# A change to a kernel

A Trainium2 kernel in raw Bass for eight cores. Each change is traced through the code before it is run; then its result is given, and at the end why.

## The inputs

From the reference program:

~~~python
D_MODEL = 1024
BATCH = 8
SEQ = 2048
DEPTH = 2
CHUNK = 64
PLE_DIM = 256
EPS = 1e-6
HG_HEADS = 4
HG_DK = 128
HG_DV = 128
HG_WIDTH = HG_HEADS * HG_DK
CONV_WIDTH = 512
CONV_K = 31
D_FF = 2816
FFN_CONV_K = 3
COL_Q = HG_WIDTH
COL_F = HG_WIDTH
COL_I = HG_HEADS * HG_DV
COL_OG = HG_HEADS * HG_DV
COL_GLU = 2 * CONV_WIDTH
COL_GATE = 2 * D_MODEL
SPLITS = tuple(int(v) for v in np.cumsum([COL_Q, COL_F, COL_I, COL_OG, COL_GLU, D_MODEL]))
IN_COLS = COL_Q + COL_F + COL_I + COL_OG + COL_GLU + COL_GATE
kernel_name = "hybrid_hgrn2_conformer_convffn_ple"
def setup_inputs(seed: int = 0) -> dict:
    key = jax.random.key(seed)
    ks = iter(jax.random.split(key, 32))
    nrm = lambda shape, scale: jax.random.normal(next(ks), shape, jnp.float32) * scale
    gain = lambda shape: 1.0 + nrm(shape, 0.01)
    return {
        "x": nrm((BATCH, SEQ, D_MODEL), 1.0),
        "p": nrm((DEPTH, BATCH, SEQ, PLE_DIM), 1.0),
        "g_mix": gain((DEPTH, D_MODEL)),
        "w_in": nrm((DEPTH, D_MODEL, IN_COLS), D_MODEL ** -0.5),
        "hg_lb_logits": nrm((DEPTH, HG_WIDTH), 0.5),
        "hg_norm_g": gain((DEPTH, HG_DV)),
        "w_br_a": nrm((DEPTH, HG_HEADS * HG_DV, D_MODEL), (HG_HEADS * HG_DV) ** -0.5),
        "b_glu": nrm((DEPTH, COL_GLU), 0.01),
        "conv_w": nrm((DEPTH, CONV_K, CONV_WIDTH), CONV_K ** -0.5),
        "conv_b": nrm((DEPTH, CONV_WIDTH), 0.01),
        "ln_g": gain((DEPTH, CONV_WIDTH)),
        "ln_b": nrm((DEPTH, CONV_WIDTH), 0.01),
        "w_br_b": nrm((DEPTH, CONV_WIDTH, D_MODEL), CONV_WIDTH ** -0.5),
        "w_out": nrm((DEPTH, D_MODEL, D_MODEL), D_MODEL ** -0.5),
        "g_ffn": gain((DEPTH, D_MODEL)),
        "w_up": nrm((DEPTH, D_MODEL, 2 * D_FF), D_MODEL ** -0.5),
        "ffn_conv_w": nrm((DEPTH, FFN_CONV_K, 2 * D_FF), FFN_CONV_K ** -0.5),
        "ffn_conv_b": nrm((DEPTH, 2 * D_FF), 0.01),
        "w_down": nrm((DEPTH, D_FF, D_MODEL), D_FF ** -0.5),
        "g_ple": gain((DEPTH, D_MODEL)),
        "w_ple_gate": nrm((DEPTH, D_MODEL, D_MODEL), D_MODEL ** -0.5),
        "w_ple_proj": nrm((DEPTH, PLE_DIM, D_MODEL), PLE_DIM ** -0.5),
        "g_final": gain((D_MODEL,)),
    }
~~~

## The kernel

This version passes the check below. Parts that the changes do not touch are left out, as marked.

~~~python
from contextlib import ExitStack
import numpy as np
import concourse.bass as bass
import concourse.mybir as mybir
from concourse.bass_utils import run_bass_kernel_spmd
F32 = mybir.dt.float32
BF16 = mybir.dt.bfloat16
AF = mybir.ActivationFunctionType
ALU = mybir.AluOpType
D = 1024
SEQ = 2048
T = 1024
NHALF = 2
DEPTH = 2
EPS = 1e-6
DFF = 2816
PH = 4
NG = 16
NLAG = 9
TAU = T // PH
HALO = NLAG - 1
NCOL = 280
C_GMIX, C_GFFN, C_GPLE, C_GFIN, C_HGN, C_BGLU, C_CB, C_LNG, C_LNB, C_FW, C_FB, C_LG0, C_LG1 = (
    0, 8, 16, 24, 32, 33, 41, 57, 73, 89, 221, 265, 269)
NCONST = 128 + 128 + 512 + 32 + 128
ARENA = 77824
NSLOT = 5
class Tl:
    __slots__ = ("ap", "w", "r", "dsem", "dcnt", "name", "dead")
    def __init__(self, ap, name=""):
        self.ap = ap
        self.w = None
        self.r = {}
        self.dsem = None
        self.dcnt = 0
        self.name = name
        self.dead = False
class Bank:
    __slots__ = ("ap", "parts")
    def __init__(self, ap, parts):
        self.ap = ap
        self.parts = parts
def _flat(ts):
    for t in ts:
        if isinstance(t, Bank):
            for p_ in t.parts:
                yield p_
        else:
            yield t
class Prog:
    ENG = ("pe", "act", "dve", "pool", "sp")
    def __init__(self, nc, es):
        self.nc = nc
        self.es = es
        self.q = {e: [] for e in self.ENG}
        self.cnt = {e: 0 for e in self.ENG}
        self.sem = {e: es.enter_context(nc.semaphore("s_" + e)) for e in self.ENG}
        self.seen = {e: {} for e in self.ENG}
        self.nsem = 0
    def new_sem(self):
        self.nsem += 1
        return self.es.enter_context(self.nc.semaphore("d%d" % self.nsem))
    def _wait(self, eng, deps):
        for k, v in deps.items():
            if self.seen[eng].get(k, 0) >= v:
                continue
            self.seen[eng][k] = v
            sem = self.sem[k] if isinstance(k, str) else k
            self.q[eng].append(lambda e, sem=sem, v=v: e.wait_ge(sem, v))
    def _deps(self, eng, reads, writes):
        deps = {}
        def add(k, v):
            if v > deps.get(k, 0):
                deps[k] = v
# ... lines 75 to 86 left out
        return deps
    def op(self, eng, fn, reads=(), writes=(), inc=True):
        self._wait(eng, self._deps(eng, reads, writes))
        if inc:
            self.cnt[eng] += 1
            c = self.cnt[eng]
            sem = self.sem[eng]
            self.q[eng].append(lambda e, fn=fn, sem=sem: fn(e).then_inc(sem, 1))
        else:
            c = self.cnt[eng] + 1
# ... lines 97 to 100 left out
        for t in _flat(writes):
            t.w = (eng, c)
            t.r = {}
    def dma(self, eng, fn, out_t=None, in_t=None, sem_t=None):
        reads = [in_t] if in_t is not None else []
        writes = [out_t] if out_t is not None else []
        self._wait(eng, self._deps(eng, reads, writes))
        st = out_t if out_t is not None else sem_t
        if st.dsem is None:
            st.dsem = self.new_sem()
        st.dcnt += 16
        sem, v = st.dsem, st.dcnt
        self.q[eng].append(lambda e, fn=fn, sem=sem: fn(e).then_inc(sem, 16))
        if out_t is not None:
            out_t.w = (sem, v)
            out_t.r = {}
        if in_t is not None:
            in_t.r[sem] = v
    def dmas(self, fns, out_t, ins=()):
        for eng in sorted({e for e, _ in fns}):
# ... lines 121 to 124 left out
        for eng, fn in fns:
            out_t.dcnt += 16
            self.q[eng].append(lambda e, fn=fn, sem=sem: fn(e).then_inc(sem, 16))
        out_t.w = (sem, out_t.dcnt)
        out_t.r = {}
# ... lines 130 to 134 left out
        def _(e):
            for f in q["pe"]:
                f(e)
        @block.scalar
        def _(e):
            for f in q["act"]:
                f(e)
        @block.vector
        def _(e):
            for f in q["dve"]:
                f(e)
        @block.gpsimd
        def _(e):
            for f in q["pool"]:
                f(e)
        @block.sync
        def _(e):
            for f in q["sp"]:
                f(e)
def build_nc(n_layers=DEPTH):
    nc = bass.Bass("TRN2", target_bir_lowering=False)
    dr = {}
    def din(name, shape):
        dr[name] = nc.dram_tensor(name, list(shape), F32, kind="ExternalInput").ap()
        return dr[name]
    xT = din("xT", [D, SEQ])
    pT = din("pT", [DEPTH, 256, SEQ])
    cvec_d = din("cvec", [DEPTH, 128, NCOL])
    const_d = din("consts", [128, NCONST])
    cwv_d = din("cwv", [DEPTH, 128, NG * NLAG * PH])
    w_in = din("w_in", [DEPTH, D, 5120])
    w_br_a = din("w_br_a", [DEPTH, 512, D])
    w_br_b = din("w_br_b", [DEPTH, 512, D])
    w_out = din("w_out", [DEPTH, D, D])
    w_up = din("w_up", [DEPTH, D, 2 * DFF])
    w_down = din("w_down", [DEPTH, DFF, D])
    w_pg = din("w_ple_gate", [DEPTH, D, D])
    w_pp = din("w_ple_proj", [DEPTH, 256, D])
    scr_u = [nc.dram_tensor("scr_u%d" % i, [128, T], BF16, kind="Internal").ap() for i in range(4)]
    scr_n = nc.dram_tensor("scr_n", [4, 128, T], BF16, kind="Internal").ap()
    outT = nc.dram_tensor("outT", [D, SEQ], F32, kind="ExternalOutput").ap()
    with ExitStack() as es:
        x_sb = es.enter_context(nc.sbuf_tensor("x_sb", [128, 8, SEQ], F32))
        h_sb = es.enter_context(nc.sbuf_tensor("h_sb", [128, 8, T], BF16))
        ws_sb = es.enter_context(nc.sbuf_tensor("ws_sb", [128, NSLOT, 4096], BF16))
        ar = es.enter_context(nc.sbuf_tensor("arena", [128, ARENA // 2], BF16))
        cv_sb = es.enter_context(nc.sbuf_tensor("cv_sb", [128, DEPTH, NCOL], F32))
        ident_sb = es.enter_context(nc.sbuf_tensor("ident", [128, 128], BF16))
        ones_sb = es.enter_context(nc.sbuf_tensor("ones", [128, 128], BF16))
        mask_sb = es.enter_context(nc.sbuf_tensor("mask", [128, 128], F32))
        smask_sb = es.enter_context(nc.sbuf_tensor("smask", [128, 512], F32))
        S32_sb = es.enter_context(nc.sbuf_tensor("S32", [128, 512], F32))
        uhalo_sb = es.enter_context(nc.sbuf_tensor("uhalo", [128, NG, HALO], BF16))
        cwv_sb = es.enter_context(nc.sbuf_tensor("cwv_sb", [128, DEPTH, NG, NLAG * PH], BF16))
        i32_sb = es.enter_context(nc.sbuf_tensor("i32", [128, 32], BF16))
        ones4_sb = es.enter_context(nc.sbuf_tensor("ones4", [128, 128], BF16))
        stash_sb = es.enter_context(nc.sbuf_tensor("stash", [128, 44, 2], BF16))
        lb_sb = es.enter_context(nc.sbuf_tensor("lb", [128, 4, 4], F32))
        lbc_sb = es.enter_context(nc.sbuf_tensor("lbc", [128, 2, 4], F32))
        hsm_sb = es.enter_context(nc.sbuf_tensor("hsm", [128, 3, 32], F32))
        lbs_sb = es.enter_context(nc.sbuf_tensor("lbs", [128, 2, 2, 4], F32))
        pss = [es.enter_context(nc.psum_tensor("ps%d" % i, [128, 1024], F32)) for i in range(4)]
        P = Prog(nc, es)
        block = es.enter_context(nc.Block())
        xt = [[[Tl(x_sb[:, kc, hf * T + t_ * 512:hf * T + (t_ + 1) * 512], "x%d_%d_%d" % (kc, hf, t_)) for t_ in range(2)]
               for hf in range(NHALF)] for kc in range(8)]
        xs = [[Bank(x_sb[:, kc, hf * T:(hf + 1) * T], xt[kc][hf]) for hf in range(NHALF)] for kc in range(8)]
        h = [[Tl(h_sb[:, kc, t_ * 512:(t_ + 1) * 512], "h%d_%d" % (kc, t_)) for t_ in range(2)] for kc in range(8)]
        slots = [Tl(ws_sb[:, i, :], "slot%d" % i) for i in range(NSLOT)]
        cv = [Tl(cv_sb[:, l, :], "cv%d" % l) for l in range(DEPTH)]
        ident = Tl(ident_sb[:], "ident")
        ones = Tl(ones_sb[:], "ones")
        mask = Tl(mask_sb[:], "mask")
        smask = Tl(smask_sb[:], "smask")
        S32 = Tl(S32_sb[:], "S32")
        uhalo = Tl(uhalo_sb[:], "uhalo")
        su_t = [Tl(scr_u[i], "scr_u%d" % i) for i in range(4)]
        sn_t = [Tl(scr_n[i], "scr_n%d" % i) for i in range(4)]
        cwv = [Tl(cwv_sb[:, l], "cwv%d" % l) for l in range(DEPTH)]
        i32 = Tl(i32_sb[:], "i32")
        ones4 = Tl(ones4_sb[:], "ones4")
        stash = Tl(stash_sb[:], "stash")
        lbt = Tl(lb_sb[:], "lb")
        lbc = Tl(lbc_sb[:], "lbc")
        elc = Tl(hsm_sb[:, 0, :], "elc")
        emc = Tl(hsm_sb[:, 1, :], "emc")
        mm_ = Tl(hsm_sb[:, 2, :], "m")
        lbs = Tl(lbs_sb[:], "lbs")
        bank_t = [Tl(pss[i // 2][:, (i % 2) * 512:(i % 2 + 1) * 512], "bank%d" % i) for i in range(8)]
        bank1 = [Bank(t.ap, (t,)) for t in bank_t]
        bank2 = [Bank(pss[k][:, :], (bank_t[2 * k], bank_t[2 * k + 1])) for k in range(4)]
        ring = {"one": list(range(8)), "two": [0, 1, 2, 3], "i1": 0, "i2": 0}
        def set_banks(one, two):
            ring["one"], ring["two"], ring["i1"], ring["i2"] = list(one), list(two), 0, 0
        def ps():
            t = bank1[ring["one"][ring["i1"] % len(ring["one"])]]
            ring["i1"] += 1
            return t
        def ps2():
            t = bank2[ring["two"][ring["i2"] % len(ring["two"])]]
            ring["i2"] += 1
            return t
        live = []
        def AR(off, nbytes, dtype=BF16, name=""):
            assert off % 4 == 0 and nbytes % 4 == 0 and off + nbytes <= ARENA, (name, off, nbytes)
            v = ar[:, off // 2:(off + nbytes) // 2]
            if dtype == F32:
                v = v.bitcast(F32)
            t = Tl(v, name)
            keep = []
            for (o, e_, old) in live:
                if o < off + nbytes and off < e_:
                    old.dead = True
                    for k, val in old.r.items():
                        if t.r.get(k, 0) < val:
                            t.r[k] = val
                    if old.w:
                        k, val = old.w
                        if t.r.get(k, 0) < val:
                            t.r[k] = val
                else:
                    keep.append((o, e_, old))
            live[:] = keep
            live.append((off, off + nbytes, t))
            return t
        def mm(out_t, out_ap, l_t, l_ap, r_t, r_ap, start, stop, inc):
            P.op("pe", lambda e: e.matmul(out_ap, l_ap, r_ap, start=start, stop=stop),
                 reads=[l_t, r_t], writes=[out_t], inc=inc)
        def act(out_t, out_ap, in_t, in_ap, func, bias=None, scale=None, rd=()):
            kw = {}
            if bias is not None:
                kw["bias"] = bias
            if scale is not None:
                kw["scale"] = scale
            P.op("act", lambda e: e.activation(out=out_ap, in_=in_ap, func=func, **kw),
                 reads=[in_t] + list(rd), writes=[out_t])
        def tt(out_t, out_ap, a_t, a_ap, b_t, b_ap, op, eng="dve"):
            P.op(eng, lambda e: e.tensor_tensor(out=out_ap, in0=a_ap, in1=b_ap, op=op),
                 reads=[a_t, b_t], writes=[out_t])
        def stt(out_t, out_ap, a_t, a_ap, scalar, b_t, b_ap, op0, op1, rd=()):
            P.op("dve", lambda e: e.scalar_tensor_tensor(out=out_ap, in0=a_ap, scalar=scalar, in1=b_ap, op0=op0, op1=op1),
                 reads=[a_t, b_t] + list(rd), writes=[out_t])
        def ts(out_t, out_ap, a_t, a_ap, s1, s2, op0, op1=None, rd=(), eng="dve"):
            if op1 is None:
                P.op(eng, lambda e: e.tensor_scalar(out=out_ap, in0=a_ap, scalar1=s1, scalar2=None, op0=op0),
                     reads=[a_t] + list(rd), writes=[out_t])
            else:
                P.op(eng, lambda e: e.tensor_scalar(out=out_ap, in0=a_ap, scalar1=s1, scalar2=s2, op0=op0, op1=op1),
                     reads=[a_t] + list(rd), writes=[out_t])
        def cp(out_t, out_ap, in_t, in_ap, eng="dve"):
            P.op(eng, lambda e: e.tensor_copy(out=out_ap, in_=in_ap), reads=[in_t], writes=[out_t])
        def mset(t, ap, val, eng="dve"):
            P.op(eng, lambda e: e.memset(ap, val), writes=[t])
        blocks = []
        wstate = {"emitted": 0, "released": -1}
        def wadd(fns):
            blocks.append(fns)
            return len(blocks) - 1
        def w_emit_upto(n):
            while wstate["emitted"] < min(n + 1, len(blocks)):
                i = wstate["emitted"]
                st = slots[i % NSLOT]
                P.dmas([("pool", lambda e, fn=fn, st=st: fn(e, st.ap)) for fn in blocks[i]], st)
                wstate["emitted"] += 1
        def wtile(i):
            assert i < wstate["emitted"], (i, wstate)
            assert i > wstate["released"]
            return slots[i % NSLOT]
        def wrel(i):
            assert i == wstate["released"] + 1, (i, wstate)
            wstate["released"] = i
            w_emit_upto(i + NSLOT)
        def blk_k(src, l, k, c0, ncol):
            def fn(e, sap):
                return e.dma_start(out=sap[:, 0:k * ncol].rearrange("p (k n) -> p k n", k=k),
                                   in_=src[l, :, c0:c0 + ncol].rearrange("(k p) n -> p k n", p=128))
            return fn
        def blk_br(l, c0):
            def fa(e, sap):
                return e.dma_start(out=sap[:, 0:2048].rearrange("p (k n) -> p k n", k=4),
                                   in_=w_br_a[l, :, c0:c0 + 512].rearrange("(k p) n -> p k n", p=128))
            def fb(e, sap):
                return e.dma_start(out=sap[:, 2048:4096].rearrange("p (k n) -> p k n", k=4),
                                   in_=w_br_b[l, :, c0:c0 + 512].rearrange("(k p) n -> p k n", p=128))
            return [fa, fb]
        def blk_wd(l, kh, c0):
            def fn(e, sap):
                return e.dma_start(out=sap[:, 0:2816].rearrange("p (k n) -> p k n", k=11),
                                   in_=w_down[l, kh * 1408:(kh + 1) * 1408, c0:c0 + 256].rearrange("(k p) n -> p k n", p=128))
            return fn
        def plan_pass(l, stages):
            W = {}
# ... lines 327 to 348 left out
        plans = {}
# ... lines 350 to 358 left out
        def load_x(hf, t_):
            c0 = hf * T + t_ * 512
            for kc in range(8):
                P.dma("sp", lambda e, kc=kc: e.dma_start(out=xt[kc][hf][t_].ap, in_=xT[kc * 128:(kc + 1) * 128, c0:c0 + 512]),
                      out_t=xt[kc][hf][t_])
# ... lines 364 to 379 left out
        def lb_ap(l, hd):
            return lbs.ap[:, l, 1, hd:hd + 1], lbs.ap[:, l, 0, hd:hd + 1], lbs
        NSCR = 65536
        def norm_steps(l, hf, gcol, dst, act_only):
            nsq = [AR(NSCR + i * 1024, 1024, BF16, "nsq%d" % i) for i in range(8)]
            nrs = [AR(NSCR + 8192 + i * 2048, 2048, F32, "nrs%d" % i) for i in range(2)]
            ss = [None, None]
            def squares(t_):
                for kc in range(8):
                    xk = xt[kc][hf][t_]
                    if act_only or kc % 2 == 0:
                        act(nsq[kc], nsq[kc].ap, xk, xk.ap, AF.Square)
                    else:
                        tt(nsq[kc], nsq[kc].ap, xk, xk.ap, xk, xk.ap, ALU.mult)
            def sums(t_):
                ss[t_] = ps()
                for kc in range(8):
                    mm(ss[t_], ss[t_].ap, ones, ones.ap, nsq[kc], nsq[kc].ap, kc == 0, kc == 7, True)
            def root(t_):
                act(nrs[t_], nrs[t_].ap, ss[t_], ss[t_].ap, AF.Ln, bias=EPS, scale=1.0 / D)
                act(nrs[t_], nrs[t_].ap, nrs[t_], nrs[t_].ap, AF.Exp, scale=-0.5)
            def scaled(t_, k0):
                for kc in range(k0, k0 + 4):
                    stt(dst[kc][t_], dst[kc][t_].ap, xt[kc][hf][t_], xt[kc][hf][t_].ap, cv[l].ap[:, gcol + kc:gcol + kc + 1],
                        nrs[t_], nrs[t_].ap, ALU.mult, ALU.mult, rd=[cv[l]])
            squares(0)
            yield
            sums(0)
            squares(1)
            yield
            sums(1)
            root(0)
            root(1)
            yield
            scaled(0, 0)
            yield
            scaled(0, 4)
            yield
            scaled(1, 0)
            yield
            scaled(1, 4)
            yield
        def weave(main, side):
            for _ in main:
                if side is not None:
                    next(side, None)
            if side is not None:
                for _ in side:
                    pass
        def kview(st, k, ncol):
            return st.ap[:, 0:k * ncol].rearrange("p (k n) -> p k n", k=k)
        def mixer(l, hf, W):
            cvl = cv[l]
            set_banks(range(8), range(4))
            sog = [AR(c * 1024, 1024, BF16, "sog%d" % c) for c in range(8)]
            sogv = ar[:, 0:4096].rearrange("p (c h t) -> p c h t", c=8, h=4)
            CB = 16384
            QT = [AR(CB + c * 3072, 1024, BF16, "QT%d" % c) for c in range(8)]
            KT = [AR(CB + c * 3072 + 1024, 1024, BF16, "KT%d" % c) for c in range(8)]
            Vtok = [AR(CB + c * 3072 + 2048, 1024, BF16, "V%d" % c) for c in range(8)]
            qkv = ar[:, CB // 2:CB // 2 + 12288].rearrange("p (c x h t) -> p c x h t", c=8, x=3, h=4)
            Ktok = [AR(40960 + i * 1024, 1024, BF16, "Ktok%d" % i) for i in range(2)]
            Sb2 = [AR(43008 + i * 1024, 1024, BF16, "Sb%d" % i) for i in range(2)]
            smT = [AR(45056 + i * 1024, 1024, BF16, "smT%d" % i) for i in range(2)]
            Sp = [S32, AR(47104, 2048, F32, "Sp1")]
            osq_ = [AR(49152 + i * 1024, 1024, BF16, "osq%d" % i) for i in range(2)]
            osd = AR(51200, 2048, F32, "osd")
            ot_ = [AR(53248 + i * 2048, 2048, F32, "ot%d" % i) for i in range(2)]
            for i in range(2):
                mset(smT[i], smT[i].ap.rearrange("p (h v) -> p h v", h=4)[64:128, :, 0:64], 0.0)
            tmp = [[AR(57344 + (s * 5 + i) * 2048, 2048, F32, "tmp%d_%d" % (s, i)) for i in range(5)] for s in range(2)]
            elc3 = elc.ap.rearrange("p (h c) -> p h c", h=4)
            emc3 = emc.ap.rearrange("p (h c) -> p h c", h=4)
            m3 = mm_.ap.rearrange("p (h c) -> p h c", h=4)
            if hf == 0:
                mset(S32, S32.ap, 0.0)
            wf, wq = wtile(W["f"]), wtile(W["q"])
            wfv, wqv = kview(wf, 8, 512), kview(wq, 8, 512)
            wv, wg = wtile(W["v"]), wtile(W["og"])
            wvv, wgv = kview(wv, 8, 512), kview(wg, 8, 512)
            def gate_mm(hd, t_, which):
                hs = slice(hd * 128, (hd + 1) * 128)
                p_ = ps()
                for kc in range(8):
                    x_ = h[kc][t_]
                    if which == "v":
                        mm(p_, p_.ap, x_, x_.ap[:, hs], wv, wvv[:, kc, :], kc == 0, kc == 7, kc == 7)
                    else:
                        w_, wv_ = {"f": (wf, wfv), "q": (wq, wqv), "og": (wg, wgv)}[which]
                        mm(p_, p_.ap, w_, wv_[:, kc, hs], x_, x_.ap, kc == 0, kc == 7, kc == 7)
                return p_
            def gate_ev(hd, t_, pf, pq, pv, pz):
                lb_a, oml_a, lb_t = lb_ap(l, hd)
                A, G, B, C, Fq = tmp[hd % 2]
                cs = slice(t_ * 4, (t_ + 1) * 4)
                j = t_ * 4 + hd
                act(A, A.ap, pf, pf.ap, AF.Tanh, scale=0.5)
                act(Fq, Fq.ap, pq, pq.ap, AF.Silu)
                act(Bank(None, sog[cs]), sogv[:, cs, hd, :], pz, pz.ap.rearrange("p (c t) -> p c t", c=4), AF.Silu)
                ts(A, A.ap, A, A.ap, oml_a, lb_a, ALU.mult, ALU.add, rd=[lb_t])
                cp(Vtok[j], Vtok[j].ap, pv, pv.ap)
                ts(G, G.ap, A, A.ap, -1.0, 1.0, ALU.mult, ALU.add)
            def gate_ph2(hd, t_):
                A, G, B, C, Fq = tmp[hd % 2]
                cs = slice(t_ * 4, (t_ + 1) * 4)
                four = lambda t: t.ap.rearrange("p (c t) -> p c t", c=4)
                act(B, B.ap, A, A.ap, AF.Ln)
                P.op("dve", lambda e, C=C, B=B: e.tensor_tensor_scan(out=C.ap, data0=smask.ap, data1=B.ap, initial=0.0,
                                                                     op0=ALU.mult, op1=ALU.add),
                     reads=[smask, B], writes=[C])
                cp(mm_, m3[:, hd, cs], C, C.ap[:, 63::128])
                act(emc, emc3[:, hd, cs], mm_, m3[:, hd, cs], AF.Exp)
                tt(C, four(C), C, four(C), mm_, m3[:, hd, cs].unsqueeze(2).to_broadcast([128, 4, 128]), ALU.subtract)
                act(B, B.ap, C, C.ap, AF.Exp)
                act(A, A.ap, C, C.ap, AF.Exp, scale=-1.0)
                cp(elc, elc3[:, hd, cs], B, B.ap[:, 127::128])
                tt(Bank(None, QT[cs]), qkv[:, cs, 0, hd, :], Fq, four(Fq), B, four(B), ALU.mult)
                tt(Bank(None, KT[cs]), qkv[:, cs, 1, hd, :], G, four(G), A, four(A), ALU.mult)
            for t_ in range(2):
                for hp_ in range(2):
                    hds = (2 * hp_, 2 * hp_ + 1)
                    last = t_ == 1 and hp_ == 1
                    if last:
                        pt = {}
                        for nm in ("f", "q", "v", "og"):
                            for hd in hds:
                                pt[hd, nm] = gate_mm(hd, t_, nm)
                            wrel(W[nm])
                        for hd in hds:
                            gate_ev(hd, t_, *[pt[hd, nm] for nm in ("f", "q", "v", "og")])
                    else:
                        for hd in hds:
                            gate_ev(hd, t_, *[gate_mm(hd, t_, nm) for nm in ("f", "q", "v", "og")])
                    for hd in hds:
                        gate_ph2(hd, t_)
            us = [AR(8192 + i * 2048, 2048, BF16, "us%d" % i) for i in range(2)]
            sgt = [AR(12288 + i * 2048, 2048, F32, "sgt%d" % i) for i in range(2)]
            UW = TAU + HALO
            uP = [AR(57344 + cc * 4 * UW * 2, 4 * UW * 2, BF16, "uP%d" % cc) for cc in range(4)]
            uPv = [t.ap.rearrange("p (q t) -> p q t", q=4) for t in uP]
            NDG = 4
            dgP = [AR(65792 + i * 2304, 2304, BF16, "dgP%d" % i) for i in range(NDG)]
            wa, wb = wtile(W["glua"]), wtile(W["glub"])
            wav, wbv = kview(wa, 8, 512), kview(wb, 8, 512)
            uc32 = [None] * 4
            lnst = {}
            def build_dg(g):
                d = dgP[g % NDG]
                tt(d, d.ap.rearrange("p (m c) -> p m c", c=32), i32, i32.ap.unsqueeze(1).to_broadcast([128, NLAG * PH, 32]),
                   cwv[l], cwv[l].ap[:, g, :].unsqueeze(2).to_broadcast([128, NLAG * PH, 32]), ALU.mult,
                   eng="pool" if g % 2 == 0 else "dve")
            def to_phases(cc):
                P.dma("sp", lambda e: e.dma_start(out=su_t[cc].ap, in_=us[cc % 2].ap), out_t=su_t[cc], in_t=us[cc % 2])
                src = su_t[cc].ap.rearrange("(q c) (f t) -> f c q t", q=4, f=PH)
                P.dmas([("sp", lambda e, f_=f_: e.dma_start(out=uPv[cc][32 * f_:32 * f_ + 32, :, HALO:UW], in_=src[f_]))
                        for f_ in range(PH)], uP[cc], [su_t[cc]])
            def fill_steps():
                set_banks((2, 3, 4, 5, 6, 7), ())
                for cc in range(4):
                    if hf == 0:
                        mset(uP[cc], uPv[cc][:, :, 0:HALO], 0.0)
                    else:
                        cp(uP[cc], uPv[cc][:, :, 0:HALO], uhalo, uhalo.ap[:, 4 * cc:4 * cc + 4, :])
                for cc in range(4):
                    usv = us[cc % 2].ap.rearrange("p (f t) -> p f t", f=PH)
                    for t_ in range(2):
                        if cc == 1 and t_ == 1:
                            set_banks((5, 6, 7), ())
                        pg = ps()
                        for kc in range(8):
                            mm(pg, pg.ap, wb, wbv[:, kc, cc * 128:(cc + 1) * 128], h[kc][t_], h[kc][t_].ap, kc == 0, kc == 7, kc == 7)
                        sg = sgt[t_]
                        act(sg, sg.ap, pg, pg.ap, AF.Sigmoid, bias=cvl.ap[:, C_BGLU + 4 + cc:C_BGLU + 5 + cc], rd=[cvl])
                        yield
                        pa = ps()
                        for kc in range(8):
                            mm(pa, pa.ap, wa, wav[:, kc, cc * 128:(cc + 1) * 128], h[kc][t_], h[kc][t_].ap, kc == 0, kc == 7, kc == 7)
                        stt(us[cc % 2], usv[:, :, t_ * 128:(t_ + 1) * 128],
                            pa, pa.ap.rearrange("p (t f) -> p f t", f=PH), cvl.ap[:, C_BGLU + cc:C_BGLU + cc + 1],
                            sg, sg.ap.rearrange("p (t f) -> p f t", f=PH), ALU.add, ALU.mult, rd=[cvl])
                        if cc >= 2:
                            build_dg((cc - 2) * 2 + t_)
                        yield
                    to_phases(cc)
                wrel(W["glub"])
                wrel(W["glua"])
                for g2 in range(NG // 2):
                    cc = g2 // 2
                    pc = ps()
                    if uc32[cc] is None:
                        uc32[cc] = AR(CB + cc * 4096, 4096, F32, "uc32_%d" % cc)
                    for j in range(2):
                        g = 2 * g2 + j
                        q_ = g % 4
                        d = dgP[g % NDG]
                        for m in range(NLAG):
                            mm(pc, pc.ap[:, j * TAU:(j + 1) * TAU], d, d.ap[:, m * 128:(m + 1) * 128],
                               uP[cc], uPv[cc][:, q_, HALO - m:HALO - m + TAU], m == 0, m == NLAG - 1, m == NLAG - 1)
                        act(uc32[cc], uc32[cc].ap[:, q_ * TAU:(q_ + 1) * TAU], pc, pc.ap[:, j * TAU:(j + 1) * TAU], AF.Identity,
                            bias=cvl.ap[:, C_CB + g:C_CB + g + 1], rd=[cvl])
                        if g + NDG < NG:
                            build_dg(g + NDG)
                    if hf == 0 and g2 % 2 == 1:
                        cp(uhalo, uhalo.ap[:, 4 * cc:4 * cc + 4, :], uP[cc], uPv[cc][:, :, TAU:UW])
                    yield
                ucb = [AR(8192 + i * 2048, 2048, BF16, "ucb%d" % i) for i in range(2)]
                sqb = [AR(12288 + i * 2048, 2048, BF16, "sqb%d" % i) for i in range(2)]
                p1, p2 = bank1[6], bank1[7]
                for cc in range(4):
                    cp(ucb[cc % 2], ucb[cc % 2].ap, uc32[cc], uc32[cc].ap)
                    act(sqb[cc % 2], sqb[cc % 2].ap, uc32[cc], uc32[cc].ap, AF.Square)
                    for src_, dst_ in ((ucb[cc % 2], p1), (sqb[cc % 2], p2)):
                        for q_ in range(4):
                            mm(dst_, dst_.ap[:, 0:TAU], ones4, ones4.ap, src_, src_.ap[:, q_ * TAU:(q_ + 1) * TAU],
                               cc == 0 and q_ == 0, cc == 3 and q_ == 3, q_ == 3)
                    yield
                mt, vt = AR(75008, 1024, F32, "mt"), AR(76032, 1024, F32, "vt")
                act(mt, mt.ap, p1, p1.ap[:, 0:TAU], AF.Identity, scale=1.0 / 512)
                tt(vt, vt.ap, mt, mt.ap, mt, mt.ap, ALU.mult)
                stt(vt, vt.ap, p2, p2.ap[:, 0:TAU], 1.0 / 512, vt, vt.ap, ALU.mult, ALU.subtract)
                act(vt, vt.ap, vt, vt.ap, AF.Ln, bias=EPS)
                act(vt, vt.ap, vt, vt.ap, AF.Exp, scale=-0.5)
                lnst["mt"], lnst["vt"] = mt, vt
            p_tr, p_sc, p_kv, p_o, p_ss = bank1[0:5]
            p_trb = p_tr.ap.bitcast(BF16)
            def rec_steps():
                h3 = lambda ap: ap.rearrange("p (h v) -> p h v", h=4)
                def keys(c):
                    kt = Ktok[c % 2]
                    for hd in range(4):
                        hs = slice(hd * 128, (hd + 1) * 128)
                        P.op("pe", lambda e, hs=hs: e.transpose(p_trb[:, hs], KT[c].ap[:, hs], ident.ap),
                             reads=[KT[c], ident], writes=[p_tr], inc=(hd == 3))
                    act(kt, kt.ap, p_tr, p_trb[:, 0:512], AF.Copy)
                    for hd in range(4):
                        b0 = hd * 128
                        mm(p_sc, p_sc.ap[:, b0 + 64:b0 + 128], KT[c], KT[c].ap[:, b0:b0 + 128], QT[c], QT[c].ap[:, b0 + 64:b0 + 128],
                           True, True, False)
                        mm(p_sc, p_sc.ap[0:64, b0:b0 + 64], KT[c], KT[c].ap[:, b0:b0 + 64], QT[c], QT[c].ap[:, b0:b0 + 64],
                           True, True, hd == 3)
                    sm, sm3, sc3 = smT[c % 2], h3(smT[c % 2].ap), h3(p_sc.ap)
                    tt(sm, sm3[:, :, 64:128], p_sc, sc3[:, :, 64:128],
                       mask, mask.ap[:, 64:128].unsqueeze(1).to_broadcast([128, 4, 64]), ALU.mult)
                    tt(sm, sm3[0:64, :, 0:64], p_sc, sc3[0:64, :, 0:64],
                       mask, mask.ap[0:64, 0:64].unsqueeze(1).to_broadcast([64, 4, 64]), ALU.mult)
                def outer(c):
                    kt = Ktok[c % 2]
                    for hd in range(4):
                        hs = slice(hd * 128, (hd + 1) * 128)
                        mm(p_kv, p_kv.ap[:, hs], kt, kt.ap[:, hs], Vtok[c], Vtok[c].ap[:, hs], True, True, hd == 3)
                    a_, b_ = Sp[c % 2], Sp[(c + 1) % 2]
                    tt(b_, b_.ap, p_kv, p_kv.ap, a_, a_.ap, ALU.add)
                    tt(b_, h3(b_.ap), b_, h3(b_.ap), elc, elc3[:, :, c:c + 1].to_broadcast([128, 4, 128]), ALU.mult)
                    if c < 7:
                        tt(b_, h3(b_.ap), b_, h3(b_.ap), emc, emc3[:, :, c + 1:c + 2].to_broadcast([128, 4, 128]), ALU.mult)
                        act(Sb2[(c + 1) % 2], Sb2[(c + 1) % 2].ap, b_, b_.ap, AF.Copy)
                def rows(c):
                    Sb, sm = Sb2[c % 2], smT[c % 2]
                    for hd in range(4):
                        hs = slice(hd * 128, (hd + 1) * 128)
                        mm(p_o, p_o.ap[:, hs], Vtok[c], Vtok[c].ap[:, hs], sm, sm.ap[:, hs], True, False, False)
                        mm(p_o, p_o.ap[:, hs], Sb, Sb.ap[:, hs], QT[c], QT[c].ap[:, hs], False, True, hd == 3)
                    act(osq_[c % 2], osq_[c % 2].ap, p_o, p_o.ap, AF.Square)
                    stt(ot_[c % 2], ot_[c % 2].ap, p_o, p_o.ap, cvl.ap[:, C_HGN:C_HGN + 1], sog[c], sog[c].ap, ALU.mult, ALU.mult, rd=[cvl, osq_[c % 2]])
                def scale(c):
                    mm(p_ss, p_ss.ap, ones, ones.ap, osq_[c % 2], osq_[c % 2].ap, True, True, True)
                    act(osd, osd.ap, p_ss, p_ss.ap, AF.Ln, bias=EPS, scale=1.0 / 128)
                    act(osd, osd.ap, osd, osd.ap, AF.Exp, scale=-0.5)
                    tt(sog[c], sog[c].ap, ot_[c % 2], ot_[c % 2].ap, osd, osd.ap, ALU.mult)
                tt(S32, h3(S32.ap), S32, h3(S32.ap), emc, emc3[:, :, 0:1].to_broadcast([128, 4, 128]), ALU.mult)
                act(Sb2[0], Sb2[0].ap, S32, S32.ap, AF.Copy)
                keys(0)
                yield
                outer(0)
                yield
                for c in range(8):
                    if c + 1 < 8:
                        keys(c + 1)
                    yield
                    rows(c)
                    yield
                    if c + 1 < 8:
                        outer(c + 1)
                    yield
                    scale(c)
                    yield
            rec = rec_steps()
            n_side = 34
            n_main = 28
            lead = 4
            done = 0
            for i, _ in enumerate(fill_steps()):
                while done * (n_main - lead) < (i + 1 - lead) * n_side:
                    next(rec, None)
                    done += 1
            for _ in rec:
                pass
            un = [AR(57344 + cc * 2048, 2048, BF16, "un%d" % cc) for cc in range(4)]
            ucs = AR(8192, 8192, BF16, "ucs")
            def ln_apply(cc):
                mt, vt = lnst["mt"], lnst["vt"]
                v3 = uc32[cc].ap.rearrange("p (q t) -> p q t", q=4)
                tt(uc32[cc], v3, uc32[cc], v3, mt, mt.ap.unsqueeze(1).to_broadcast([128, 4, TAU]), ALU.subtract)
                tt(uc32[cc], v3, uc32[cc], v3, vt, vt.ap.unsqueeze(1).to_broadcast([128, 4, TAU]), ALU.mult)
                for q_ in range(4):
                    g = 4 * cc + q_
                    act(un[cc], un[cc].ap[:, q_ * TAU:(q_ + 1) * TAU], uc32[cc], v3[:, q_, :], AF.Silu,
                        bias=cvl.ap[:, C_LNB + g:C_LNB + g + 1], scale=cvl.ap[:, C_LNG + g:C_LNG + g + 1], rd=[cvl])
                P.dma("sp", lambda e: e.dma_start(out=sn_t[cc].ap, in_=un[cc].ap), out_t=sn_t[cc], in_t=un[cc])
            def to_channels():
                src = scr_n.rearrange("k (f c) (q t) -> q c k f t", f=PH, q=4)
                dst = ar[:, 4096:8192].rearrange("p (k f t) -> p k f t", k=4, f=PH)
                P.dmas([("sp", lambda e, q_=q_: e.dma_start(out=dst[32 * q_:32 * q_ + 32], in_=src[q_])) for q_ in range(4)], ucs, sn_t)
# ... lines 693 to 769 left out
        def ple_in(l, hf):
            pbt = AR(45056 + hf * 4096, 4096, BF16, "pb%d" % hf)
            pbv = pbt.ap.rearrange("p (k n) -> p k n", k=2)
            P.dma("pool", lambda e: e.dma_start(out=pbv, in_=pT[l, :, hf * T:(hf + 1) * T].rearrange("(k p) n -> p k n", p=128)), out_t=pbt)
            return pbt, pbv
        def ffn(l, hf, W, pb):
# ... lines 776 to 778 left out
            ZW = 1028
# ... lines 780 to 785 left out
            def ffn_finish(j):
                par = j % 2
                sg = sgt[par]
                ag, av = a1[par][0], a1[par][1]
                act(sg, sg.ap, ag, ag.ap, AF.Silu)
                tt(actT[j], actT[j].ap, av, av.ap, sg, sg.ap, ALU.mult)
# ... lines 792 to 855 left out
        def alt_h():
            tiles = [[None, None] for _ in range(8)]
            for kc in range(8):
                for t_ in range(2):
                    tiles[kc][t_] = AR(16384 + kc * 2048 + t_ * 1024, 1024, BF16, "hp%d_%d" % (kc, t_))
            return tiles
        def ple(l, hf, W, h, pbt, pbv):
            set_banks((6, 7), (0, 1, 2))
            sg2 = [AR(i * 4096, 4096, F32, "psg%d" % i) for i in range(2)]
            tp2 = [AR(8192 + i * 4096, 4096, F32, "ptp%d" % i) for i in range(2)]
            for ob in range(2):
                wg_, wp_ = wtile(W["pg%d" % ob]), wtile(W["pp%d" % ob])
                wgv, wpv = kview(wg_, 8, 512), kview(wp_, 2, 512)
                for oi in range(4):
                    oc = ob * 4 + oi
                    os_ = slice(oi * 128, (oi + 1) * 128)
                    sg, tp = sg2[oi % 2], tp2[oi % 2]
                    pg = ps2()
                    for t_ in range(2):
                        sl = slice(t_ * 512, (t_ + 1) * 512)
                        for kc in range(8):
                            mm(pg, pg.ap[:, sl], wg_, wgv[:, kc, os_], h[kc][t_], h[kc][t_].ap, kc == 0, kc == 7, kc == 7)
                    pp = ps2()
                    for t_ in range(2):
                        sl = slice(t_ * 512, (t_ + 1) * 512)
                        for kc in range(2):
                            mm(pp, pp.ap[:, sl], wp_, wpv[:, kc, os_], pbt, pbv[:, kc, sl], kc == 0, kc == 1, kc == 1)
                    act(sg, sg.ap, pg, pg.ap, AF.Sigmoid)
                    tt(tp, tp.ap, sg, sg.ap, pp, pp.ap, ALU.mult)
                    tt(xs[oc][hf], xs[oc][hf].ap, tp, tp.ap, xs[oc][hf], xs[oc][hf].ap, ALU.add)
                    yield
                wrel(W["pg%d" % ob])
                wrel(W["pp%d" % ob])
        out_tiles = []
        def final_steps(hf):
# ... lines 891 to 908 left out
            for t_ in range(2):
                for kc in range(8):
# ... lines 911 to 914 left out
                    dst = outT[kc * 128:(kc + 1) * 128, hf * T + t_ * 512:hf * T + (t_ + 1) * 512]
                    P.dma("sp", lambda e, o=o, dst=dst: e.dma_start(out=dst, in_=o.ap), in_t=o, sem_t=o)
                    if kc % 4 == 3:
                        yield
        set_banks(range(8), range(4))
        for _ in norm_steps(0, 0, C_GMIX, h, False):
            pass
        P._wait("sp", {"act": P.cnt["act"]})
        load_x(1, 0)
        load_x(1, 1)
        P.dma("pool", lambda e: e.dma_start(out=i32.ap, in_=const_d[:, 768:800]), out_t=i32)
        P.dma("pool", lambda e: e.dma_start(out=ones4.ap, in_=const_d[:, 800:928]), out_t=ones4)
        for l in range(DEPTH):
            P.dma("pool", lambda e, l=l: e.dma_start(out=cwv[l].ap.rearrange("p g m -> p (g m)"), in_=cwv_d[l, :, :]), out_t=cwv[l])
        w_emit_upto(wstate["released"] + NSLOT)
        for l in range(n_layers):
            weave(mixer(l, 0, plans[(l, "mix", 0)]), norm_steps(l, 1, C_GMIX, h, True))
            weave(mixer(l, 1, plans[(l, "mix", 1)]), norm_steps(l, 0, C_GFFN, h, True))
            pb = [None, None]
            weave(ffn(l, 0, plans[(l, "ffn", 0)], pb), norm_steps(l, 1, C_GFFN, h, True))
            weave(ffn(l, 1, plans[(l, "ffn", 1)], pb), norm_steps(l, 0, C_GPLE, h, True))
            hp = alt_h()
            weave(ple(l, 0, plans[(l, "ple", 0)], h, *pb[0]), norm_steps(l, 1, C_GPLE, hp, True))
            if l + 1 < n_layers:
                nxt = norm_steps(l + 1, 0, C_GMIX, h, True)
            else:
                nxt = final_steps(0)
            weave(ple(l, 1, plans[(l, "ple", 1)], hp, *pb[1]), nxt)
        set_banks(range(8), range(4))
        for _ in final_steps(1):
            pass
        P._wait("sp", {t.dsem: t.dcnt for t in out_tiles})
        P.run(block)
    return nc
def _cvec(inp):
    cv = np.zeros((DEPTH, 128, NCOL), np.float32)
    f = lambda a: np.asarray(a, np.float32)
    for l in range(DEPTH):
        cv[l, :, C_GMIX:C_GMIX + 8] = f(inp["g_mix"])[l].reshape(8, 128).T
        cv[l, :, C_GFFN:C_GFFN + 8] = f(inp["g_ffn"])[l].reshape(8, 128).T
        cv[l, :, C_GPLE:C_GPLE + 8] = f(inp["g_ple"])[l].reshape(8, 128).T
        cv[l, :, C_GFIN:C_GFIN + 8] = f(inp["g_final"]).reshape(8, 128).T
        cv[l, :, C_HGN] = f(inp["hg_norm_g"])[l]
        cv[l, :, C_BGLU:C_BGLU + 8] = f(inp["b_glu"])[l].reshape(8, 128).T
        for col, name in ((C_CB, "conv_b"), (C_LNG, "ln_g"), (C_LNB, "ln_b")):
            cv[l, :, col:col + NG] = np.tile(f(inp[name])[l].reshape(NG, 32).T, (PH, 1))
# ... lines 961 to 965 left out
def _cwv(inp):
    w = np.asarray(inp["conv_w"], np.float32)
    out = np.zeros((DEPTH, PH, 32, NG, NLAG, PH), np.float32)
    for m in range(NLAG):
        for a in range(PH):
            for b in range(PH):
                d = PH * m + b - a
                if 0 <= d <= 30:
                    out[:, a, :, :, m, b] = w[:, 30 - d, :].reshape(DEPTH, NG, 32).transpose(0, 2, 1)
    return out.reshape(DEPTH, 128, NG * NLAG * PH)
def _consts():
# ... lines 977 to 984 left out
    c[:, 768:800] = np.tile(np.eye(32, dtype=np.float32), (PH, 1))
    c[:, 800:928] = np.kron(np.eye(PH, dtype=np.float32), np.ones((32, 32), np.float32))
    return c
_NC_CACHE = {}
# ... lines 989 to 998 left out
    cwv = _cwv(inp)
# ... lines 1000 to 1014 left out
~~~

## The check

Each version is built for the chip and then run in the instruction-level simulator with its race detector on. The run must end, and the outputs must be finite and agree with the reference within bounds. A version can fail by a data race, a semaphore race, a deadlock, NaN or inf, wrong values, a read of memory that it has not written, or a refusal by the build. The simulator fills memory that was never written with NaN and refuses most reads of bytes that still belong to an earlier tile.

## Change 1, to the kernel above

~~~diff
--- before.py
+++ after.py
@@ -171,6 +171,8 @@
     w_pg = din("w_ple_gate", [DEPTH, D, D])
     w_pp = din("w_ple_proj", [DEPTH, 256, D])
     scr_u = [nc.dram_tensor("scr_u%d" % i, [128, T], BF16, kind="Internal").ap() for i in range(4)]
+    scr_dg = [[nc.dram_tensor("scr_dg%d_%d" % (l, g), [128, NLAG * 128], BF16, kind="Internal").ap() for g in range(NG)]
+              for l in range(DEPTH)]
     scr_n = nc.dram_tensor("scr_n", [4, 128, T], BF16, kind="Internal").ap()
     outT = nc.dram_tensor("outT", [D, SEQ], F32, kind="ExternalOutput").ap()
     with ExitStack() as es:
@@ -209,6 +211,7 @@
         S32 = Tl(S32_sb[:], "S32")
         uhalo = Tl(uhalo_sb[:], "uhalo")
         su_t = [Tl(scr_u[i], "scr_u%d" % i) for i in range(4)]
+        dg_t = [[Tl(scr_dg[l][g], "scr_dg%d_%d" % (l, g)) for g in range(NG)] for l in range(DEPTH)]
         sn_t = [Tl(scr_n[i], "scr_n%d" % i) for i in range(4)]
         cwv = [Tl(cwv_sb[:, l], "cwv%d" % l) for l in range(DEPTH)]
         i32 = Tl(i32_sb[:], "i32")
@@ -252,6 +255,10 @@
                         k, val = old.w
                         if t.r.get(k, 0) < val:
                             t.r[k] = val
+                    if o < off:
+                        keep.append((o, off, old))
+                    if off + nbytes < e_:
+                        keep.append((off + nbytes, e_, old))
                 else:
                     keep.append((o, e_, old))
             live[:] = keep
@@ -426,6 +433,18 @@
             if side is not None:
                 for _ in side:
                     pass
+        def build_taps(l, g, d, eng):
+            tt(d, d.ap.rearrange("p (m c) -> p m c", c=32), i32, i32.ap.unsqueeze(1).to_broadcast([128, NLAG * PH, 32]),
+               cwv[l], cwv[l].ap[:, g, :].unsqueeze(2).to_broadcast([128, NLAG * PH, 32]), ALU.mult, eng=eng)
+        def taps_ahead(l, side):
+            ring_ = [AR(53280 + i * 2304, 2304, BF16, "tap%d" % i) for i in range(4)]
+            for g in range(NG):
+                d = ring_[g % 4]
+                build_taps(l, g, d, "dve")
+                P.dma("sp", lambda e, d=d, g=g: e.dma_start(out=dg_t[l][g].ap, in_=d.ap), out_t=dg_t[l][g], in_t=d)
+                if g % 2 == 1:
+                    next(side, None)
+                    yield
         def kview(st, k, ncol):
             return st.ap[:, 0:k * ncol].rearrange("p (k n) -> p k n", k=k)
         def mixer(l, hf, W):
@@ -443,7 +462,7 @@
             smT = [AR(45056 + i * 1024, 1024, BF16, "smT%d" % i) for i in range(2)]
             Sp = [S32, AR(47104, 2048, F32, "Sp1")]
             osq_ = [AR(49152 + i * 1024, 1024, BF16, "osq%d" % i) for i in range(2)]
-            osd = AR(51200, 2048, F32, "osd")
+            osd = [AR(51200, 2048, F32, "osd0"), None]
             ot_ = [AR(53248 + i * 2048, 2048, F32, "ot%d" % i) for i in range(2)]
             for i in range(2):
                 mset(smT[i], smT[i].ap.rearrange("p (h v) -> p h v", h=4)[64:128, :, 0:64], 0.0)
@@ -488,10 +507,12 @@
                                                                      op0=ALU.mult, op1=ALU.add),
                      reads=[smask, B], writes=[C])
                 cp(mm_, m3[:, hd, cs], C, C.ap[:, 63::128])
+                yield
+                tt(C, four(C), C, four(C), mm_, m3[:, hd, cs].unsqueeze(2).to_broadcast([128, 4, 128]), ALU.subtract)
                 act(emc, emc3[:, hd, cs], mm_, m3[:, hd, cs], AF.Exp)
-                tt(C, four(C), C, four(C), mm_, m3[:, hd, cs].unsqueeze(2).to_broadcast([128, 4, 128]), ALU.subtract)
                 act(B, B.ap, C, C.ap, AF.Exp)
                 act(A, A.ap, C, C.ap, AF.Exp, scale=-1.0)
+                yield
                 cp(elc, elc3[:, hd, cs], B, B.ap[:, 127::128])
                 tt(Bank(None, QT[cs]), qkv[:, cs, 0, hd, :], Fq, four(Fq), B, four(B), ALU.mult)
                 tt(Bank(None, KT[cs]), qkv[:, cs, 1, hd, :], G, four(G), A, four(A), ALU.mult)
@@ -510,8 +531,10 @@
                     else:
                         for hd in hds:
                             gate_ev(hd, t_, *[gate_mm(hd, t_, nm) for nm in ("f", "q", "v", "og")])
-                    for hd in hds:
-                        gate_ph2(hd, t_)
+                    gens = [gate_ph2(hd, t_) for hd in hds]
+                    for _ in range(3):
+                        for g_ in gens:
+                            next(g_, None)
             us = [AR(8192 + i * 2048, 2048, BF16, "us%d" % i) for i in range(2)]
             sgt = [AR(12288 + i * 2048, 2048, F32, "sgt%d" % i) for i in range(2)]
             UW = TAU + HALO
@@ -522,12 +545,15 @@
             wa, wb = wtile(W["glua"]), wtile(W["glub"])
             wav, wbv = kview(wa, 8, 512), kview(wb, 8, 512)
             uc32 = [None] * 4
+            osd[1] = AR(75008, 2048, F32, "osd1")
             lnst = {}
-            def build_dg(g):
+            def get_dg(g):
                 d = dgP[g % NDG]
-                tt(d, d.ap.rearrange("p (m c) -> p m c", c=32), i32, i32.ap.unsqueeze(1).to_broadcast([128, NLAG * PH, 32]),
-                   cwv[l], cwv[l].ap[:, g, :].unsqueeze(2).to_broadcast([128, NLAG * PH, 32]), ALU.mult,
-                   eng="pool" if g % 2 == 0 else "dve")
+                if l == 0 and hf == 0:
+                    build_taps(l, g, d, "pool" if g % 2 == 0 else "dve")
+                    P.dma("sp", lambda e: e.dma_start(out=dg_t[l][g].ap, in_=d.ap), out_t=dg_t[l][g], in_t=d)
+                else:
+                    P.dma("sp", lambda e: e.dma_start(out=d.ap, in_=dg_t[l][g].ap), out_t=d, in_t=dg_t[l][g])
             def to_phases(cc):
                 P.dma("sp", lambda e: e.dma_start(out=su_t[cc].ap, in_=us[cc % 2].ap), out_t=su_t[cc], in_t=us[cc % 2])
                 src = su_t[cc].ap.rearrange("(q c) (f t) -> f c q t", q=4, f=PH)
@@ -558,7 +584,7 @@
                             pa, pa.ap.rearrange("p (t f) -> p f t", f=PH), cvl.ap[:, C_BGLU + cc:C_BGLU + cc + 1],
                             sg, sg.ap.rearrange("p (t f) -> p f t", f=PH), ALU.add, ALU.mult, rd=[cvl])
                         if cc >= 2:
-                            build_dg((cc - 2) * 2 + t_)
+                            get_dg((cc - 2) * 2 + t_)
                         yield
                     to_phases(cc)
                 wrel(W["glub"])
@@ -575,10 +601,13 @@
                         for m in range(NLAG):
                             mm(pc, pc.ap[:, j * TAU:(j + 1) * TAU], d, d.ap[:, m * 128:(m + 1) * 128],
                                uP[cc], uPv[cc][:, q_, HALO - m:HALO - m + TAU], m == 0, m == NLAG - 1, m == NLAG - 1)
+                    for j in range(2):
+                        g = 2 * g2 + j
+                        q_ = g % 4
                         act(uc32[cc], uc32[cc].ap[:, q_ * TAU:(q_ + 1) * TAU], pc, pc.ap[:, j * TAU:(j + 1) * TAU], AF.Identity,
                             bias=cvl.ap[:, C_CB + g:C_CB + g + 1], rd=[cvl])
                         if g + NDG < NG:
-                            build_dg(g + NDG)
+                            get_dg(g + NDG)
                     if hf == 0 and g2 % 2 == 1:
                         cp(uhalo, uhalo.ap[:, 4 * cc:4 * cc + 4, :], uP[cc], uPv[cc][:, :, TAU:UW])
                     yield
@@ -593,7 +622,7 @@
                             mm(dst_, dst_.ap[:, 0:TAU], ones4, ones4.ap, src_, src_.ap[:, q_ * TAU:(q_ + 1) * TAU],
                                cc == 0 and q_ == 0, cc == 3 and q_ == 3, q_ == 3)
                     yield
-                mt, vt = AR(75008, 1024, F32, "mt"), AR(76032, 1024, F32, "vt")
+                mt, vt = AR(65792, 1024, F32, "mt"), AR(66816, 1024, F32, "vt")
                 act(mt, mt.ap, p1, p1.ap[:, 0:TAU], AF.Identity, scale=1.0 / 512)
                 tt(vt, vt.ap, mt, mt.ap, mt, mt.ap, ALU.mult)
                 stt(vt, vt.ap, p2, p2.ap[:, 0:TAU], 1.0 / 512, vt, vt.ap, ALU.mult, ALU.subtract)
@@ -632,7 +661,7 @@
                     tt(b_, h3(b_.ap), b_, h3(b_.ap), elc, elc3[:, :, c:c + 1].to_broadcast([128, 4, 128]), ALU.mult)
                     if c < 7:
                         tt(b_, h3(b_.ap), b_, h3(b_.ap), emc, emc3[:, :, c + 1:c + 2].to_broadcast([128, 4, 128]), ALU.mult)
-                        act(Sb2[(c + 1) % 2], Sb2[(c + 1) % 2].ap, b_, b_.ap, AF.Copy)
+                        cp(Sb2[(c + 1) % 2], Sb2[(c + 1) % 2].ap, b_, b_.ap)
                 def rows(c):
                     Sb, sm = Sb2[c % 2], smT[c % 2]
                     for hd in range(4):
@@ -642,12 +671,16 @@
                     act(osq_[c % 2], osq_[c % 2].ap, p_o, p_o.ap, AF.Square)
                     stt(ot_[c % 2], ot_[c % 2].ap, p_o, p_o.ap, cvl.ap[:, C_HGN:C_HGN + 1], sog[c], sog[c].ap, ALU.mult, ALU.mult, rd=[cvl, osq_[c % 2]])
                 def scale(c):
-                    mm(p_ss, p_ss.ap, ones, ones.ap, osq_[c % 2], osq_[c % 2].ap, True, True, True)
-                    act(osd, osd.ap, p_ss, p_ss.ap, AF.Ln, bias=EPS, scale=1.0 / 128)
-                    act(osd, osd.ap, osd, osd.ap, AF.Exp, scale=-0.5)
-                    tt(sog[c], sog[c].ap, ot_[c % 2], ot_[c % 2].ap, osd, osd.ap, ALU.mult)
+                    for i in range(2):
+                        p_, o_ = (p_ss, p_tr)[i], osd[i]
+                        mm(p_, p_.ap, ones, ones.ap, osq_[i], osq_[i].ap, True, True, True)
+                        act(o_, o_.ap, p_, p_.ap, AF.Ln, bias=EPS, scale=1.0 / 128)
+                        act(o_, o_.ap, o_, o_.ap, AF.Exp, scale=-0.5)
+                def rooted(c):
+                    for i in range(2):
+                        tt(sog[c + i], sog[c + i].ap, ot_[i], ot_[i].ap, osd[i], osd[i].ap, ALU.mult)
                 tt(S32, h3(S32.ap), S32, h3(S32.ap), emc, emc3[:, :, 0:1].to_broadcast([128, 4, 128]), ALU.mult)
-                act(Sb2[0], Sb2[0].ap, S32, S32.ap, AF.Copy)
+                cp(Sb2[0], Sb2[0].ap, S32, S32.ap)
                 keys(0)
                 yield
                 outer(0)
@@ -655,16 +688,21 @@
                 for c in range(8):
                     if c + 1 < 8:
                         keys(c + 1)
-                    yield
+                        if c > 0 and c % 2 == 0:
+                            rooted(c - 2)
+                        yield
                     rows(c)
                     yield
                     if c + 1 < 8:
                         outer(c + 1)
-                    yield
-                    scale(c)
-                    yield
+                        yield
+                    if c % 2 == 1:
+                        scale(c - 1)
+                        yield
+                rooted(6)
+                yield
             rec = rec_steps()
-            n_side = 34
+            n_side = 29
             n_main = 28
             lead = 4
             done = 0
@@ -932,7 +970,10 @@
             weave(mixer(l, 1, plans[(l, "mix", 1)]), norm_steps(l, 0, C_GFFN, h, True))
             pb = [None, None]
             weave(ffn(l, 0, plans[(l, "ffn", 0)], pb), norm_steps(l, 1, C_GFFN, h, True))
-            weave(ffn(l, 1, plans[(l, "ffn", 1)], pb), norm_steps(l, 0, C_GPLE, h, True))
+            side = norm_steps(l, 0, C_GPLE, h, True)
+            weave(ffn(l, 1, plans[(l, "ffn", 1)], pb), taps_ahead(l + 1, side) if l + 1 < n_layers else side)
+            for _ in side:
+                pass
             hp = alt_h()
             weave(ple(l, 0, plans[(l, "ple", 0)], h, *pb[0]), norm_steps(l, 1, C_GPLE, hp, True))
             if l + 1 < n_layers:
~~~

### Trace

1. The hunks, in order.
   - `scr_dg` and `dg_t`: 32 internal DRAM tensors of [128, 1152] bf16, one Tl each.
   - `AR`: keeps the uncovered pieces of an overlapped old tile in `live`.
   - `build_taps` and `taps_ahead`: four arena tiles from 53280, builds on dve, stores on sp.
   - `osd` becomes a list, with `osd[1]` at 75008.
   - `gate_ph2` becomes a generator with two yields, and its driver calls `next` three times per head.
   - `get_dg` builds and stores, or loads, where `build_dg` only built.
   - In the conv loop the two evacuations come after both groups' matmuls.
   - `mt` and `vt` move to 65792 and 66816.
   - The `Sb2` copies go from act to dve.
   - `scale` takes two chunks, using `p_ss` and `p_tr`; `rooted` is new; the yields change and `n_side` is 29.
   - The ffn weave runs `taps_ahead` as its side.

2. `AR`. For old range (o, e_) and new range (off, off+nbytes), the left piece is kept if `o < off` and the right if `off + nbytes < e_`. The old tile's `r` and `w` pass to the new tile, and a second allocation over a remainder inherits them too. Example: `dgP0` is 65792..68096. `mt` takes 65792..66816 and 66816..68096 remains. `vt` takes 66816..67840 and inherits from that remainder. Without the kept piece `vt` would have lost `dgP0`'s PE reads, so the hunk closes this move.

3. Arena ranges in the mixer. `dgP` ends at 65792 + 4*2304 = 75008. `osd[1]` is 75008..77056, under 77824. `uP` ends at 57344 + 4*2112 = 65792. `osd[1]` lies over `tmp1_3` (73728..75776) and `tmp1_4` (75776..77824), whose emission ended with the gate loop, and their accesses are inherited. Could the side norm's `nrs` (73728..77824) kill it early? The side runs only on a mixer yield, and `for _ in rec: pass` precedes the printed tail. The old `mt` lay in that range too. Closed.

4. `gate_ph2`. Three `next` calls run three segments; the third reaches the end and the default `None` absorbs the stop. Heads of a pair use `tmp[0]` and `tmp[1]`, so interleaving shares only `mm_`, `emc` and `elc`, with separate slices and tracked Tls. C is centred before both exponentials, and `emc` reads `mm_`, not C. Same values.

5. `rec_steps` yields. The prologue gives 2; c = 0..6 give 3 each, 21; c = 7 gives 1 for rows; odd c give 4 scales; the final `rooted(6)` gives 1. The total is 29, equal to `n_side`. `fill_steps` gives 16 + 8 + 4 = 28, equal to `n_main`. Numbered calls: rows0 4, rows1 7, scale0 9, keys3 with rooted0 10, rows2 11, rows3 14, scale2 16, rooted2 17, rows4 18, rows5 21, scale4 23, rooted4 24, rows6 25, rows7 27, scale6 28, rooted6 29.

6. Does `uc32` overlay chunks still to be read? After fill yield i, the calls done are ceil((i-3)*29/24).
   - `uc32[0]`, 16384..20480, covers chunk 0 and QT1. It is allocated after i = 15 with 15 calls done; rows1 is call 7.
   - `uc32[1]`, up to 24576, ends in KT2. After i = 17, 17 calls; rows2 is 11.
   - `uc32[2]`, up to 28672, ends in V3. After i = 19, 20 calls; rows3 is 14.
   - `uc32[3]`, 28672..32768, covers chunk 4 and QT5. After i = 21, ceil(21.75) = 22 calls; rows5 is 21.

   The last margin is one call, and it holds.

7. Double buffers. `scale(0)` reads `osq_[0]` and `osq_[1]` after rows0 and rows1. `rooted(0)` at call 10 reads `ot_[0]` and `ot_[1]` before rows2 (call 11) overwrites `ot_[0]`. Middle: scale2 at 16, rooted2 at 17, rows4 at 18. End: scale6 at 28, rooted6 at 29. `osd[i]` is reread before the next scale. All sog chunks are finished.

8. PSUM. `p_tr` is bank 0, and `scale` overwrites it whole with a start matmul. The earlier transposes were copied out to `kt`, and keys3 comes after the Ln read; the bank Tl tracks each. Rec starts at i = 4, where two calls touch banks 0, 1 and 2. The fill ring (2..7) has by then handed out 2 through 6; bank 2 was consumed at i = 0 and its Tl orders the write. From i = 6 the ring is 5, 6, 7. In the conv loop, group j = 1 starts in the bank that holds j = 0's finished sum. The Trainium skill's PSUM page says a first matmul clears bits, not data, over the bank, so 256 finished columns survive and are then read. Closed.

9. `get_dg`. In (0,0) `build_taps` writes d, sp stores it, and `d.r` holds the store's semaphore, so the rebuild for g+4 waits. Elsewhere the load names `in_t=dg_t[l][g]`, so it waits on the store, and `out_t=d`, so it waits on PE's reads of group g-4. The closure variables that change from call to call, `d` and `g`, are locals of `get_dg`, so late binding is harmless. Does sp deadlock? The load of g+4 is emitted after g's matmuls, whose inputs come from earlier sp entries; no cycle. The Trainium skill's DMA page says two DMAs on one queue are unordered unless the completion semaphore is waited on; the Tl waits provide that. One semaphore per `dg_t` and per loaded `dgP` adds 32 + 12 = 44. Printed names suggest roughly 90 before, though omitted lines prevent an exact total.

10. `taps_ahead(1, side)` runs in `ffn(0, 1)`. Its tiles span 53280..62496, above pb1's end at 53248 and below `nsq` at 65536. It writes `dg_t[1][0..15]` before layer 1 loads any, and `cwv[1]` was loaded at the start. Ring reuse waits on the store through `d.r`. Might ffn still use bytes there? The ffn allocations are left out. The side norm already rewrites `h`, which the up projections need, so a correct ffn yields only after its up phase reads. That suggests the up temporaries are finished, but the omitted lines do not prove it. The norm side gets eight `next` calls inside, one more than its seven yields, so the trailing loop finds it finished. The later `ot0` (53248..55296) takes part of tap0 and leaves its tail in `live`.

11. The copies to `Sb2` on dve read fp32 `Sp` in SBUF and write bf16; this is legal, and PE waits through the Tl.

12. No fault was found. The riskiest new access is `uc32[3]` over QT5, closed by 22 calls against the 21 needed; next is the taps ring in ffn, whose allocations are unseen. The forecast is a pass.

Verdict before the run: it passes the check (chance of passing: 82 in 100).

### Result

The version passed the check. It also gave the right result on a Trainium2 chip.

## Why change 1 passed

A near version failed with a data race:

~~~text
RaceCondition: Single-core race (core 0)
WRITE(arena) without proper synchronization with prior op READ(arena) that updates d102 to 16, but this WRITE only waited on d102 >= 0. The prior op is SDMA packets on HWDGE queue of SP (qSPDynamicHW) engines 0,1,2,3,4,5,6,7,8,9,10,11,12,13,14,15 (#139 on engine 0).
Prior Instruction I-18894 :  SP DMACopy out=[dt.bfloat16@scr_dg1_15_set:[[1152, 128], [1, 1152]]] in=[dt.bfloat16@arena_set+30096:[[38912, 128], [1, 1152]]] queue=qSPDynamicHW mode=Copy oob_is_err=True cce_op=AluOpType.bypass single_packet=False ant_dge_precooked=True  update:S[d102]+=16
[cut]
~~~

From that version to this one:

~~~diff
--- before.py
+++ after.py
@@ -256,4 +256,8 @@
                         if t.r.get(k, 0) < val:
                             t.r[k] = val
+                    if o < off:
+                        keep.append((o, off, old))
+                    if off + nbytes < e_:
+                        keep.append((off + nbytes, e_, old))
                 else:
                     keep.append((o, e_, old))
~~~

The weakest place is the byte range of the tap tiles. `taps_ahead` puts tap3 at 53280 + 3*2304 = 60192, ending at 62496. Its last store, for g = 15, may still be reading these bytes when the layer 1 mixer takes them for `tmp`. There tmp0_1 covers 59392..61440 and tmp0_2 covers 61440..63488, so tap3 straddles two new tiles.

The rule comes from the code: a new tile waits only for old tiles that `AR` still finds in `live`. With `keep.append((off + nbytes, e_, old))`, tmp0_1 leaves (61440, 62496, tap3) in `live`, and tmp0_2 inherits the store's semaphore.

The near version lacks these lines. Its message names a read at arena element 30096, which is byte 60192, by the copy into scr_dg1_15, with d102 rising to 16. That is tap3. The later write "only waited on d102 >= 0". The printed part of the message does not name that write. Likely it is ACT's `act(B, B.ap, A, A.ap, AF.Ln)` into tmp0_2: tmp0_1 had removed tap3 from `live`. VectorE's write of G does wait on d102, but B depends on A, which was written before G.

The trace in hindsight. The forecast was right. Step 2 decided it by showing how `AR` keeps a remainder, though only for `dgP0` under `mt` and `vt`. Step 10 noted that `ot0` leaves tap0's tail in `live`, but no step took tap3 to tmp0_1 and tmp0_2, where the near version raced. Step 12 ranked `uc32[3]` over QT5 as riskiest instead; that margin, 22 calls against 21, recounts correctly. Step 4's "shares only" is too narrow: both heads of a pair also write the same `QT[cs]` and `KT[cs]` tiles, in separate head slices of tracked Tls, so its conclusion stands.

Step 10's argument about ffn's temporaries and step 9's "roughly 90" semaphores rested on left-out lines or a guess. The pass settles both for the simulator and the build: no overlap was reported and the semaphores sufficed. The reported chip run gave the right result as well.

To carry over. When a change places tiles in a hand-managed arena so that an old tile straddles two later ones, check that the second later tile still inherits the old tile's pending accesses, stores out of it included.
